# A change to a kernel

A Trainium2 kernel in raw Bass. Each change is traced through the code before it is run; then its result is given, and at the end why.

## The inputs

From the reference program:

~~~python
D_MODEL = 1024
BATCH = 1
SEQ = 1024
DEPTH = 1
DEC_BATCH = 8
DEC_SEQ = 1
PAST_LEN = 2048
PAGE_SIZE = 128
HEAD_DIM = 64
RET_WIDTH = D_MODEL // 2
RET_HEADS = RET_WIDTH // HEAD_DIM
NSA_WIDTH = D_MODEL - RET_WIDTH
NSA_HEADS = NSA_WIDTH // HEAD_DIM
NSA_KV_HEADS = 2
NSA_GROUP = NSA_HEADS // NSA_KV_HEADS
KV_WIDTH = NSA_KV_HEADS * HEAD_DIM
MIX_WIDTH = RET_WIDTH + NSA_WIDTH
N_BRANCH = 3
IN_SPLITS = (RET_WIDTH, RET_WIDTH, RET_WIDTH, RET_WIDTH, NSA_WIDTH,
             KV_WIDTH, KV_WIDTH, KV_WIDTH, KV_WIDTH, KV_WIDTH, KV_WIDTH,
             NSA_HEADS * N_BRANCH)
IN_WIDTH = 4 * RET_WIDTH + NSA_WIDTH + 6 * KV_WIDTH + NSA_HEADS * N_BRANCH
D_FF = 4 * D_MODEL
CMP_BLOCK = 64
CMP_HIDDEN = HEAD_DIM
N_SELECT = 16
WINDOW = 512
Q_BLOCK = 128
RET_CHUNK = 128
ROPE_BASE = 10000.0
EPS = 1e-6
NEG = -1e30
SCALE = HEAD_DIM ** -0.5
kernel_name = 'hymba_retnet_nsa_step'
~~~

The reference program's inputs, by name, type and shape:

~~~text
x_prompt: float32 [1, 1024, 1024]
x_sample: float32 [8, 1, 1024]
state_ret: float32 [1, 8, 8, 64, 64]
cache_cmp_k: float32 [1, 160, 128, 2, 64]
cache_cmp_v: float32 [1, 160, 128, 2, 64]
cache_sel_k: float32 [1, 160, 128, 2, 64]
cache_sel_v: float32 [1, 160, 128, 2, 64]
cache_win_k: float32 [1, 8, 512, 2, 64]
cache_win_v: float32 [1, 8, 512, 2, 64]
page_table: int32 [8, 16]
ln_pre_mix: float32 [1, 1024]
w_in: float32 [1, 1024, 3352]
ret_gn_w: float32 [1, 512]
cmp_pos_k: float32 [1, 64, 64]
cmp_w1_k: float32 [1, 64, 64, 64]
cmp_w2_k: float32 [1, 64, 64]
cmp_pos_v: float32 [1, 64, 64]
cmp_w1_v: float32 [1, 64, 64, 64]
cmp_w2_v: float32 [1, 64, 64]
w_o: float32 [1, 1024, 1024]
ln_post_mix: float32 [1, 1024]
ln_pre_ffn: float32 [1, 1024]
w_up: float32 [1, 1024, 4096]
w_down: float32 [1, 4096, 1024]
ln_post_ffn: float32 [1, 1024]
~~~

## The kernel

This version passes the check below. Parts that the changes do not touch are left out, as marked.

~~~python
import math
from contextlib import ExitStack
import numpy as np
import concourse.bass as bass
from concourse import mybir
ALU = mybir.AluOpType
ACT = mybir.ActivationFunctionType
AX = mybir.AxisListType
F32 = mybir.dt.float32
F32R = mybir.dt.float32r
BF16 = mybir.dt.bfloat16
I32 = mybir.dt.int32
P = 128
D_MODEL, SEQ, DEC = 1024, 1024, 8
HD = 64
RH, NH, G, R = 8, 8, 2, 4
PAST, PAGE, WIN = 2048, 128, 512
# ... lines 18 to 23 left out
TOK = SEQ + DEC
# ... lines 25 to 32 left out
CP = 40
_COLS = [("ident", P), ("perm", P), ("center", P), ("ones", P), ("causal", P), ("winlow", P),
         ("cos", TOK), ("sin", TOK), ("inner", RH * P), ("qdec", 4 * P), ("kdec", RH), ("cdec", 4),
         ("gamma", 4), ("cmpbias", NB * CP), ("cmpvalid", NB * CP),
         ("headmean2", 2)]
_DEC_COLS = [("ownblocks", DEC * G * NBLK), ("ownrow", DEC), ("earlier", NBLK * NBLK), ("headrows", ROWS)]
def _places(columns):
    at, o = {}, 0
    for name, width in columns:
        at[name] = (o, o + width)
        o += width
    return at, o
CO, CW = _places(_COLS)
DO, DW = _places(_DEC_COLS)
def constants():
    main, decoded = np.zeros((P, CW), np.float32), np.zeros((ROWS, DW), np.float32)
    def put(name, a):
        a = np.asarray(a, np.float32)
        c, (lo, hi) = (main, CO[name]) if name in CO else (decoded, DO[name])
        c[:a.shape[0], lo:hi] = a.reshape(a.shape[0], hi - lo)
# ... lines 53 to 78 left out
    place = np.arange(CP)
# ... lines 80 to 83 left out
    row = np.arange(ROWS)
    own = row[:, None] // R == np.arange(DEC * G)[None, :]
# ... lines 86 to 88 left out
    put("earlier", np.broadcast_to(nu[None, None, :] < nu[None, :, None], (ROWS, NBLK, NBLK)))
    put("ownrow", row[:, None] // NH == np.arange(DEC)[None, :])
    put("headrows", row[:, None] // R == row[None, :] // R)
# ... lines 92 to 111 left out
class Memory:
    def __init__(self, nc):
# ... lines 114 to 121 left out
        self.ident_bf = self.place("ident_bf", [P, P], BF16, o + 1280)
        self.causal_bf = self.place("causal_bf", [P, P], BF16, o + 1536)
# ... lines 124 to 134 left out
        self.hi = self.place("act_hi", [P, KT, TOK], F32R, o)
        self.lo = self.place("act_lo", [P, KT, TOK], F32R, o + KT * T1)
        o += 70208
        self.N = o
        self.nqT = self.place("nqT", [P, 4, TOK], F32, o)
# ... lines 140 to 148 left out
        lo = (base + CO["cos"][0] * 4 + 31) // 32 * 32
        self.kcsT = self.place("cmp_kT_decoded", [HD, 4 * P], F32, lo)
        self.kcpT = self.place("cmp_kT_prompt", [P, G, CP], F32, lo + 2048)
        self.vcs = self.place("cmp_v_decoded", [P, 4, P], F32, lo + 2400 - 32)
        self.vcp = self.place("cmp_v_prompt", [CP, P], F32, lo + 4416)
        self.tables = lo
# ... lines 155 to 160 left out
    def c(self, name, rows=P):
        lo, hi = CO[name]
        return self.const[0:rows, lo:hi]
# ... lines 164 to 170 left out
class Stream:
    def __init__(self, ctx, m, ps, x_hi=None, x_lo=None):
        self.m, self.ps = m, ps
        self.x_hi, self.x_lo = x_hi or m.hi, x_lo or m.lo
# ... lines 175 to 197 left out
    def multiply_chunk(self, pe, n, t):
# ... lines 199 to 202 left out
        cols = slice(t * TN, (t + 1) * TN)
        matmul3(pe, self.ps[:, t, 0:TN], self.m.whi[n % 2], self.m.wlo[n % 2], self.x_hi[:, :, cols],
                self.x_lo[:, :, cols]).then_inc(self.tile_done, 1)
    def multiply(self, pe, n, slot, x_hi=None, x_lo=None):
# ... lines 207 to 209 left out
        for t in range(3):
            pe.wait_ge(self.bank_free, n * 3 + (t + 1))
            cols = slice(t * TN, (t + 1) * TN)
# ... lines 213 to 215 left out
    def tiles(self, eng, n):
        for t in range(3):
            eng.wait_ge(self.tile_done, n * 3 + (6 + t + 1))
            yield t, slice(t * TN, (t + 1) * TN), self.ps[:, t, 0:TN]
    def evacuated(self, n, t):
        return n * 3 + (3 + t + 1)
def stage_prepare(nc, m, ps, io):
    with Stage(nc, "prep") as ctx:
# ... lines 224 to 235 left out
        sums = m.small[:, 0:NB + 1]
        rstd = m.small[:, 16:16 + NB + 1]
        units = [(kt, h) for h in range(3) for kt in range(KT)]
        def span(h):
            return (slice(0, 512), slice(512, 1024), slice(SEQ, TOK))[h]
# ... lines 241 to 261 left out
        def _(act):
# ... lines 263 to 277 left out
            for u, (kt, h) in enumerate(units):
                act.wait_ge(turned, u + 1)
                cols = span(h)
                act.activation(m.hi[:, kt, cols], ps[:, u % 6, 0:cols.stop - cols.start], ACT.Copy,
                               scale=m.lnT[:, kt:kt + 1]).then_inc(hi_done, 1)
        @block.vector
        def _(dve):
            for h in range(2):
                part = slice(4 * h, 4 * h + 4)
# ... lines 287 to 299 left out
            for u, (kt, h) in enumerate(units):
                dve.wait_ge(hi_done, u + 1)
                cols = span(h)
                dve.scalar_tensor_tensor(m.lo[:, kt, cols], ps[:, u % 6, 0:cols.stop - cols.start],
                                         m.lnT[:, kt:kt + 1], m.hi[:, kt, cols].bitcast(F32),
                                         ALU.mult, ALU.subtract).then_inc(lo_done, 1)
            dve.wait_ge(const_loaded, 16)
            for dst, name in ((m.ident_bf, "ident"), (m.causal_bf, "causal"), (m.winlow_bf, "winlow")):
# ... lines 308 to 326 left out
def stage_project(nc, m, ps, io):
    with Stage(nc, "proj") as ctx:
# ... lines 329 to 332 left out
        qT = [m.place(f"ret_qT{i}", [P, TOK], F32, at) for i, at in enumerate(sets)]
        kT = [m.place(f"ret_kT{i}", [P, TOK], F32, at + T1) for i, at in enumerate(sets)]
        vT = [m.place(f"ret_vT{i}", [P, TOK], F32, at + 2 * T1) for i, at in enumerate(sets)]
        sq = [m.place(f"ret_squares{i}", [P, TOK], F32, at + T1) for i, at in enumerate(sets)]
# ... lines 337 to 373 left out
        def chunk(t):
            return slice(t * TN, (t + 1) * TN)
# ... lines 376 to 383 left out
        def _(pe):
# ... lines 385 to 421 left out
            def scores(j, pair):
                if pair:
                    pe.wait_ge(scores_masked, 4 * j + pair)
                for b in range(2):
                    cols = slice((2 * pair + b) * P, (2 * pair + b + 1) * P)
                    for h in range(2):
                        rows = slice(h * HD, (h + 1) * HD)
                        last = pe.matmul(ps[:, 3 + h, b * P:(b + 1) * P], kT[j % 2][rows, cols], qT[j % 2][rows, cols], start=True, stop=True)
                last.then_inc(scores_made, 1)
            def dec_out(j):
                pe.wait_ge(state_made, 8 * j + 8)
                for b in range(DEC):
                    for h in range(2):
                        rows = slice(h * HD, (h + 1) * HD)
# ... lines 436 to 438 left out
            def outputs(j, pair):
# ... lines 440 to 444 left out
                for b in range(2):
                    i = 2 * pair + b
                    for h in range(2):
                        rows = slice(h * HD, (h + 1) * HD)
# ... lines 449 to 526 left out
        def _(act):
# ... lines 528 to 531 left out
            for turn, slot in slots:
# ... lines 533 to 535 left out
                if turn == 4:
                    evacuate(n, t, m.nqT[:, n - NQ0, :], scale=SCALE)
# ... lines 538 to 547 left out
                elif slot == 1:
# ... lines 549 to 551 left out
                    for h in range(2):
                        cols = slice(h * HD, (h + 1) * HD)
# ... lines 554 to 566 left out
                elif slot == 11:
# ... lines 568 to 570 left out
                    for e, (part, wide) in enumerate(((rs[:, 0:2 * NB], vT[j % 2][:, 0:SEQ].rearrange("p (a f) -> p a f", f=HD)),
                                                      (rs[0:DEC, 2 * NB:], kv_dec[:, 0, :].rearrange("p (a f) -> p a f", f=HD)))):
                        act.wait_ge(rstd_ready, 2 * j + e + 1)
                        act.activation(wide, part.unsqueeze(2).broadcast_to(list(wide.shape)), ACT.Copy).then_inc(rstd_wide, 1)
# ... lines 575 to 584 left out
        def _(dve):
# ... lines 586 to 597 left out
            def decay_q(j):
# ... lines 599 to 601 left out
                dve.tensor_tensor(qd[:].rearrange("p (b n) -> p b n", n=P), qT[j % 2][:, 0:SEQ].rearrange("p (b n) -> p b n", n=P),
                                  m.c("qdec")[:, j * P:(j + 1) * P].unsqueeze(1).broadcast_to([P, NB, P]),
                                  ALU.mult).then_inc(q_decayed, 1)
            def make_diag(j):
                dve.wait_ge(dec_copied, j + 1)
                dve.tensor_tensor(v_diag[:], kv_dec[:, 1:2, :].broadcast_to([DEC, DEC, P]),
                                  m.c("ident")[0:DEC, 0:DEC].unsqueeze(2).broadcast_to([DEC, DEC, P]),
# ... lines 609 to 622 left out
            def make_dec_state(j):
                dve.wait_ge(state_loaded, 32 * j + 32)
                dve.wait_ge(outer_made, j + 1)
                for h in range(2):
                    rows = slice(h * HD, (h + 1) * HD)
                    dve.scalar_tensor_tensor(s_new[rows], s_in[rows], m.c("gamma")[rows, j:j + 1],
                                             blocks(ps[rows, 3:5, :])[:, :, rows], ALU.mult, ALU.add).then_inc(dec_state, 1)
            def mask(j, pair):
# ... lines 631 to 633 left out
                dve.tensor_tensor(aT[pair % 2][:], ps[:, 3:5, 0:2 * P].rearrange("p a (b n) -> p a b n", n=P),
                                  m.c("inner")[:, j * 2 * P:(j + 1) * 2 * P].rearrange("p (a n) -> p a n", n=P).unsqueeze(2)
                                  .broadcast_to([P, 2, 2, P]), ALU.mult).then_inc(scores_masked, 1)
# ... lines 637 to 650 left out
            def norm(j):
                dve.wait_ge(rstd_turned, j + 1)
                dve.wait_ge(gated, 3 * j + 3)
                for cols, bank in ((slice(SEQ, TOK), 5), (slice(0, 512), 3), (slice(512, SEQ), 4)):
# ... lines 655 to 709 left out
        def _(pool):
            def load_state(j):
                for h in range(2):
                    rows = slice(h * HD, (h + 1) * HD)
                    pool.dma_start(s_in[rows], s_src[2 * j + h].rearrange("d b e -> d b e")).then_inc(state_loaded, 16)
            load_state(0)
            for j in range(4):
                pool.wait_ge(state_made, 8 * j + 8)
                for h in range(2):
                    rows = slice(h * HD, (h + 1) * HD)
                    pool.dma_start(p_dst[2 * j + h], states[rows, NB - 1, rows]).then_inc(state_stored, 16)
                pool.wait_ge(dec_state, 2 * j + 2)
                for h in range(2):
                    rows = slice(h * HD, (h + 1) * HD)
# ... lines 724 to 747 left out
def stage_cache(nc, m, ps, io):
    with Stage(nc, "cache") as ctx:
# ... lines 750 to 768 left out
        A, W = m.A, m.M + 4 * TOK * 4
# ... lines 770 to 779 left out
        bias = m.small[:, 32:34]
# ... lines 781 to 807 left out
        def take(i):
            lo, hi = DO[i]
            return dc[:, lo:hi]
# ... lines 811 to 837 left out
        def wait_loaded(eng, loaded, at, times):
            for who, (_, count) in SHARES.items():
                eng.wait_ge(loaded[who][at], 16 * (count + (who == "pool")) * times)
# ... lines 841 to 868 left out
        def _(pool):
            pool.wait_ge(table_loaded, 16)
            load_round(pool, "pool", 0)
            pool.memset(m.kcpT[:], 0.0).then_inc(zeroed, 1)
# ... lines 873 to 885 left out
        def _(pe):
            def first_product(n):
# ... lines 888 to 898 left out
                for d in range(HD):
                    for h in range(2):
                        rows, to = slice(h * HD, (h + 1) * HD), (h + d) % 2
# ... lines 902 to 904 left out
            def second_product(n):
# ... lines 906 to 911 left out
                for h in range(2):
                    rows = slice(h * HD, (h + 1) * HD)
# ... lines 914 to 924 left out
            def score(n):
# ... lines 926 to 930 left out
                half = slice((c % 2) * ROWS, (c % 2 + 1) * ROWS)
# ... lines 932 to 993 left out
        def _(act):
# ... lines 995 to 998 left out
            for n, (kv, r) in enumerate(rounds):
# ... lines 1000 to 1016 left out
                for h in range(2):
                    src = ps[:, SECOND_BANK[h], :]
                    if kv == 0:
                        act.activation(m.kcsT[0:HD, (2 * r + h) * P:(2 * r + h + 1) * P], src[0:HD, 0:128], ACT.Copy, scale=0.5).then_inc(second_out, 1)
                        if r == 0:
                            for b in range(2):
                                act.activation(m.kcpT[b * HD:(b + 1) * HD, :, 32 * h:32 * h + NB],
# ... lines 1024 to 1030 left out
            act.activation(pc[:], pc[:], ACT.Exp, bias=col[:, 1:2], accum_out=col[:, 2:3]).then_inc(cmp_exp, 1)
# ... lines 1032 to 1040 left out
            act.activation(p[:, 0:PAST + 1], p[:, 0:PAST + 1], ACT.Exp, bias=col[:, 6:7], accum_out=col[:, 8:9]).then_inc(soft_exp, 1)
            act.wait_ge(soft_dve, 11)
            act.activation(p[:, PAST + 1:], p[:, PAST + 1:], ACT.Exp, bias=col[:, 7:8], accum_out=col[:, 9:10]).then_inc(soft_exp, 1)
# ... lines 1044 to 1054 left out
        def _(dve):
# ... lines 1056 to 1058 left out
            def gelu(n):
# ... lines 1060 to 1063 left out
                if r == 0:
                    dve.tensor_tensor(bias[:, kv:kv + 1], own[:, 144:145], other[:, 144:145], ALU.add).then_inc(bias_ready, 1)
                    dve.wait_ge(bias_ready, kv + 1)
                dve.scalar_tensor_tensor(xh[:, 0:w], own[:, 0:w], bias[:, kv:kv + 1], other[:, 0:w], ALU.add, ALU.add).then_inc(hidden_in, 1)
# ... lines 1068 to 1078 left out
            for h in range(NH):
                src = m.nqT[(h % 2) * HD:(h % 2 + 1) * HD, h // 2, SEQ:TOK]
# ... lines 1081 to 1089 left out
            for h in range(NH):
                g = h // R
                src = m.nqT[(h % 2) * HD:(h % 2 + 1) * HD, h // 2, SEQ:TOK]
# ... lines 1093 to 1110 left out
            step.done(dve.tensor_reduce(col[:, 0:1], pc[:], AX.X, ALU.max))
# ... lines 1112 to 1125 left out
            step.done(dve.tensor_reduce(imp[:, 0, :].rearrange("p (h q) -> p h q", h=2),
                                        halves[:].rearrange("p (h b q g) -> p h q b g", h=2, b=4, g=G), AX.XY, ALU.add))
# ... lines 1128 to 1132 left out
            mine = imp[:, 1, :].unsqueeze(2).broadcast_to([ROWS, NBLK, NBLK])
            others = imp[:, 1, :].unsqueeze(1).broadcast_to([ROWS, NBLK, NBLK])
# ... lines 1135 to 1139 left out
            step.done(dve.tensor_tensor(eq[:], eq[:], take("earlier").rearrange("p (i j) -> p i j", j=NBLK), ALU.mult))
# ... lines 1141 to 1145 left out
            step.done(dve.tensor_reduce(imp[:, 2, :], gt[:], AX.X, ALU.add))
# ... lines 1147 to 1153 left out
            for c in (0, 2, 1, 3):
                cols = slice(c * 512, (c + 1) * 512)
# ... lines 1156 to 1158 left out
                soft.done(dve.tensor_tensor(p[:, cols].rearrange("p (q h t) -> p q h t", q=4, h=2),
                                            scores.rearrange("p (q h t) -> p q h t", q=4, h=2),
                                            imp[:, 3, :].rearrange("p (h q) -> p q h", h=2)[:, 4 * c:4 * c + 4].unsqueeze(3)
                                            .broadcast_to([ROWS, 4, 2, CB]), ALU.add))
# ... lines 1163 to 1167 left out
            soft.done(dve.tensor_reduce(col[:, 4:5], p[:, 0:PAST + 1], AX.X, ALU.max))
            soft.fence(dve)
            soft.done(dve.tensor_scalar(col[:, 6:7], col[:, 4:5], -1.0, None, ALU.mult))
            soft.done(dve.tensor_reduce(col[:, 5:6], p[:, PAST + 1:], AX.X, ALU.max))
            soft.fence(dve)
            soft.done(dve.tensor_scalar(col[:, 7:8], col[:, 5:6], -1.0, None, ALU.mult))
            soft.done(dve.tensor_scalar(pc[:], pc[:], gates[:, 0:1], None, ALU.mult))
            for w, cols in enumerate((slice(0, PAST + 1), slice(PAST + 1, PAST + WIN + 2))):
                dve.wait_ge(soft_exp, w + 1)
                soft.done(dve.reciprocal(col[:, 10 + w:11 + w], col[:, 8 + w:9 + w]))
                soft.fence(dve)
                soft.done(dve.tensor_scalar(p[:, cols], p[:, cols], col[:, 10 + w:11 + w], gates[:, 1 + w:2 + w], ALU.mult, ALU.mult))
                soft.fence(dve)
                soft.done(dve.tensor_scalar(pn[:, w, :], take("ownrow"), p[:, cols.stop - 1:cols.stop], None, ALU.mult))
            out = Steps(out_dve)
            for i in range(2):
                dve.wait_ge(odd_out, i + 1)
                out.done(dve.tensor_tensor(o_sum[:, 4 * i:4 * i + 4, :], o_odd[:, 4 * i:4 * i + 4, :],
                                           ps[0:ROWS, 5 + i, :].rearrange("p (b f) -> p b f", f=P), ALU.add))
            out.fence(dve)
            out.done(dve.tensor_tensor(o_sum[:], o_sum[:], take("ownrow").unsqueeze(2).broadcast_to([ROWS, DEC, P]), ALU.mult))
            out.fence(dve)
            out.done(dve.tensor_reduce(o_row[:], o_sum[:].rearrange("p b f -> p f b"), AX.X, ALU.add))
            out.fence(dve)
            out.done(dve.tensor_tensor(o_row[:], o_row[:], ps[0:ROWS, 4, 0:P], ALU.add))
            dve.wait_ge(out_turned, 1)
            for h in range(NH):
                g = h // R
                dve.tensor_copy(m.mixT[(h % 2) * HD:(h % 2 + 1) * HD, 4 + h // 2, SEQ:TOK],
                                ps[g * HD:(g + 1) * HD, 3, h:ROWS:NH]).then_inc(placed, 1)
def stage_attend(nc, m, ps, io):
    with Stage(nc, "att") as ctx:
        s = ctx.semaphore
        casts, sel_scores, win_scores, maxima = s("casts"), s("sel_scores"), s("win_scores"), s("maxima")
        exps, coef, scaled = s("exps"), s("coef"), s("scaled")
        k_hi, k_lo, q_hi, q_lo, half_out = s("k_hi"), s("k_lo"), s("q_hi"), s("q_lo"), s("half_out")
        turned, copied = s("turned"), s("copied")
        cmp_turned, cmp_copied, out_made, out_copied = s("cmp_turned"), s("cmp_copied"), s("out_made"), s("out_copied")
        PW = SEQ + WIN + P + CP
        p = [m.place(f"att_p{i}", [P, PW], F32, m.ring + 6816 * i) for i in range(3)]
        pcm = [m.place(f"att_p_cmp{i}", [P, R, CP], F32, m.ring + 20448 + 640 * i) for i in range(2)]
        col = m.place("att_columns", [P, 3, 12], F32, m.ring + 21728)
        bias_bf = m.place("att_cmp_bias", [P, NB, CP], BF16, m.ring + 21888)
        q_split = [m.place(f"att_q_split{i}", [P, NH // 2, 2, P], F32R, m.A + 57344 + 4096 * i) for i in range(2)]
        half = m.place("att_out_half", [HD, 4, P], F32, m.A + 65536)
        tok = (NB + 1) * P * 4
        o = m.N + 8 * TOK * 4
        sel_hi = m.place("sel_kT_hi", [P, G, SEQ], F32R, o)
        win_hi = m.place("win_kT_hi", [P, G, SEQ], F32R, o + 4 * tok)
        sel_lo = m.place("sel_kT_lo", [P, G, TOK], F32R, m.N + 4 * TOK * 4)
        win_lo = m.place("win_kT_lo", [P, G, TOK], F32R, m.N + 6 * TOK * 4)
        pT = [m.place(f"att_pT{i}", [P, 13, R, P], F32, m.A + 26624 * i) for i in range(2)]
        pcT = [m.place(f"att_p_cmpT{i}", [CP, R, P], F32, m.A + 53248 + 2048 * i) for i in range(2)]
        steps = [(i, g, r) for i in range(NB) for g in range(G) for r in range(R)]
        KW = WIN // P + 1
        def window(i):
            return max(0, i - KW + 1), i + 1
        groups, first_group = [], []
        for k, (i, g, r) in enumerate(steps):
            n = i + 1 + min(i + 1, KW)
            first_group.append(len(groups))
            groups += [(k, a, min(a + 4, n)) for a in range(0, n, 4)]
        first_group.append(len(groups))
        def block_cols(i, a):
            return slice(a * P, (a + 1) * P) if a <= i else slice(SEQ + (a - i - 1) * P, SEQ + (a - i) * P)
        block = ctx.enter_context(nc.Block())
        @block.tensor
        def _(pe):
            def keys(bank, g, a, w, hi, lo, q):
                for n, k in enumerate((hi, lo)):
                    if w == P:
                        last = pe.matmul(ps[:, bank, 0:2 * P].rearrange("p (a n) -> p a n", n=P), q,
                                         k[:, g, a:a + P].unsqueeze(1).broadcast_to([P, 2, P]), start=(n == 0), stop=(n == 1))
                    else:
                        last = pe.matmul(ps[:, bank, 0:w], q, k[:, g, a:a + w], start=(n == 0), stop=(n == 1))
                return last
            def sel_keys(k):
                i, g, r = steps[k]
                h = g * R + r
                q = q_split[i % 2][:, h // 2, h % 2, :]
                if g == 0 and r == 0:
                    pe.wait_ge(q_lo, 2 * i + 2)
                if k:
                    pe.wait_ge(exps, 3 * k - 2)
                for a in range(0, (i + 1) * P, 512):
# ... lines 1253 to 1258 stand in the diff
                q = q_split[i % 2][:, h // 2, h % 2, :]
                if k:
# ... lines 1261 to 1278 stand in the diff
                for n in range(first_group[k], first_group[k + 1]):
                    _, a, b = groups[n]
                    if n >= 2:
                        pe.wait_ge(copied, n - 1)
                    for x in range(a, b):
                        last = pe.transpose(ps[:, 4 + n % 2, (x - a) * P:(x - a + 1) * P], p[k % 3][:, block_cols(i, x)], m.c("ident"))
                    last.then_inc(turned, 1)
                if r == R - 1:
                    grp = k // R
                    if grp >= 2:
                        pe.wait_ge(out_copied, 2 * (grp - 1))
                    for x in range(R):
                        last = pe.transpose(ps[0:CP, 6 + grp % 2, x * P:(x + 1) * P], pcm[grp % 2][:, x, :], m.c("ident"))
                    last.then_inc(cmp_turned, 1)
            def output(grp, part):
                i, g, _ = steps[grp * R]
                n = i + 1 + min(i + 1, KW)
                lo, _ = window(i)
                if part == 0:
                    pe.wait_ge(copied, first_group[(grp + 1) * R])
                    pe.wait_ge(cmp_copied, grp + 1)
                rows = slice(g * HD, (g + 1) * HD)
                out = [ps[e * HD:(e + 1) * HD, 6 + grp % 2, :] for e in range(2)]
                pairs = (n + 2) // 2
                first, end = 2 * (pairs * part // 4), min(2 * (pairs * (part + 1) // 4), n + 1)
                for y in range(first, end):
                    if y == 0:
                        last = pe.matmul(out[1], m.vcp[:, rows], pcT[grp % 2][:], start=True, stop=False)
                    else:
                        x = y - 1
                        v = m.sv_tok[:, x, rows] if x <= i else m.wv_tok[:, lo + x - i - 1, rows]
                        last = pe.matmul(out[x % 2], v, pT[grp % 2][:, x, :, :], start=(x == 0), stop=(x >= n - 2))
                if part == 3:
                    last.then_inc(out_made, 1)
            pe.wait_ge(casts, 1)
            pe.wait_ge(k_lo, 2)
            for k in range(len(steps) + 6):
                if k < len(steps):
                    sel_keys(k)
                if 2 <= k < len(steps) + 2:
                    turn(k - 2)
                if k < len(steps):
                    other_keys(k)
                if k >= R + 2:
                    output((k - 2) // R - 1, (k - 2) % R)
        @block.scalar
        def _(act):
            def split_q(i):
                for e in range(2):
                    rows = slice(e * HD, (e + 1) * HD)
                    act.activation(q_split[i % 2][rows, :, e, :], m.nqT[rows, :, i * P:(i + 1) * P], ACT.Copy).then_inc(q_hi, 1)
            act.activation(sel_hi[:], m.selkT[:, :, 0:SEQ], ACT.Copy).then_inc(k_hi, 1)
            act.activation(win_hi[:], m.winkT[:, :, 0:SEQ], ACT.Copy).then_inc(k_hi, 1)
            split_q(0)
            for k in range(len(steps) + 2):
                if k % 8 == 2 and k // 8 + 1 < NB:
                    split_q(k // 8 + 1)
                if k >= 2:
                    t = k - 2
                    for n in range(first_group[t], first_group[t + 1]):
                        _, a, b = groups[n]
                        act.wait_ge(turned, n + 1)
                        if t % R == 0 and t // R >= 2:
                            act.wait_ge(out_made, t // R - 1)
                        act.activation(pT[(t // R) % 2][:, a:b, t % R, :],
                                       ps[:, 4 + n % 2, 0:(b - a) * P].rearrange("p (a n) -> p a n", n=P), ACT.Copy).then_inc(copied, 1)
                    if t % R == R - 1:
                        grp = t // R
                        act.wait_ge(cmp_turned, grp + 1)
                        act.activation(pcT[grp % 2][:], ps[0:CP, 6 + grp % 2, :].rearrange("p (a n) -> p a n", n=P), ACT.Copy).then_inc(cmp_copied, 1)
                if k < len(steps):
                    i, g, r = steps[k]
                    grp = k // R
                    if k >= 3:
                        act.wait_ge(turned, first_group[k - 2])
                    if k >= 2 * R and r == 0:
                        act.wait_ge(cmp_turned, grp - 1)
                    c = col[:, k % 3, :]
                    act.wait_ge(maxima, 3 * k + 1)
                    w = (i + 1) * P
                    act.activation(p[k % 3][:, 0:w], ps[:, 0:2, :].rearrange("p a n -> p (a n)")[:, 0:w], ACT.Exp,
                                   bias=c[:, 1:2], accum_out=c[:, 4:5]).then_inc(exps, 1)
                    act.wait_ge(maxima, 3 * k + 3)
# ... lines 1362 to 1368 stand in the diff
            def split_q(i):
                for e in range(2):
                    rows, other = slice(e * HD, (e + 1) * HD), slice((1 - e) * HD, (2 - e) * HD)
                    dve.wait_ge(q_hi, 2 * i + e + 1)
                    dve.tensor_tensor(q_split[i % 2][other, :, e, :], m.nqT[rows, :, i * P:(i + 1) * P],
                                      q_split[i % 2][rows, :, e, :].bitcast(F32), ALU.subtract).then_inc(q_lo, 1)
            def add_halves(grp):
                i, g, _ = steps[grp * R]
                dve.wait_ge(out_made, grp + 1)
                if grp:
                    dve.wait_ge(out_copied, 2 * grp)
                dve.tensor_copy(half[:], ps[HD:P, 6 + grp % 2, :].rearrange("p (a n) -> p a n", n=P)).then_inc(half_out, 1)
                dve.wait_ge(half_out, grp + 1)
                for e in range(2):
                    dve.tensor_tensor(m.mixT[e * HD:(e + 1) * HD, 4 + 2 * g:6 + 2 * g, i * P:(i + 1) * P],
                                      ps[0:HD, 6 + grp % 2, :].rearrange("p (a e n) -> p e a n", e=2, n=P)[:, e],
                                      half[:].rearrange("p (a e) n -> p e a n", e=2)[:, e], ALU.add).then_inc(out_copied, 1)
            dve.tensor_copy(bias_bf[:], m.c("cmpbias").rearrange("p (a n) -> p a n", n=CP)).then_inc(casts, 1)
            for n, (k, hi, lo) in enumerate(((m.selkT, sel_hi, sel_lo), (m.winkT, win_hi, win_lo))):
                dve.wait_ge(k_hi, n + 1)
                dve.tensor_tensor(lo[:, :, 0:SEQ], k[:, :, 0:SEQ], hi[:].bitcast(F32), ALU.subtract).then_inc(k_lo, 1)
            split_q(0)
            for k in range(len(steps) + 2):
                if k < len(steps):
                    i, g, r = steps[k]
                    c = col[:, k % 3, :]
                    dve.wait_ge(sel_scores, k + 1)
                    if k >= 3:
                        dve.wait_ge(scaled, 3 * (k - 2))
                    dve.tensor_reduce(c[:, 1:2], ps[:, 0:2, :].rearrange("p a n -> p (a n)")[:, 0:(i + 1) * P], AX.X, ALU.max, negate=True).then_inc(maxima, 1)
                if 1 <= k <= len(steps):
                    t = k - 1
                    i, g, r = steps[t]
                    h = g * R + r
                    c = col[:, t % 3, :]
                    dve.wait_ge(exps, 3 * (t + 1))
                    dve.reciprocal(c[:, 6:9], c[:, 3:6]).then_inc(coef, 1)
                    dve.wait_ge(coef, 2 * t + 1)
                    dve.tensor_tensor(c[:, 9:12], c[:, 6:9], m.gate_tok[:, i, 3 * h:3 * h + 3], ALU.mult).then_inc(coef, 1)
                    dve.wait_ge(coef, 2 * t + 2)
                    w = (i + 1) * P
                    dve.tensor_scalar(p[t % 3][:, 0:w], p[t % 3][:, 0:w], c[:, 10:11], None, ALU.mult).then_inc(scaled, 1)
                    w = min(i + 1, KW) * P
                    dve.tensor_scalar(p[t % 3][:, SEQ:SEQ + w], p[t % 3][:, SEQ:SEQ + w], c[:, 11:12], None, ALU.mult).then_inc(scaled, 1)
                    pc = pcm[(t // R) % 2][:, r, :]
                    dve.scalar_tensor_tensor(pc, pc, c[:, 9:10], m.c("cmpvalid")[:, i * CP:(i + 1) * CP], ALU.mult, ALU.mult).then_inc(scaled, 1)
                if k % 8 == 3 and k // 8 + 1 < NB:
                    split_q(k // 8 + 1)
                if k < len(steps):
                    i, g, r = steps[k]
# ... lines 1419 to 1425 stand in the diff
            add_halves(len(steps) // R - 1)
def rstd_tiles(m, ps, bank, acc, rep, sums_in, spread, mean_in, root, ready):
    def pe_part(pe):
        for t in range(3):
            sums_in(pe, t)
            pe.matmul(ps[:, bank + t, 0:TN], m.c("ones"), acc[:, t * TN:(t + 1) * TN], start=True, stop=True).then_inc(spread, 1)
    def dve_part(dve):
        for t in range(3):
            dve.wait_ge(spread, t + 1)
            dve.tensor_scalar(rep[:, t * TN:(t + 1) * TN], ps[:, bank + t, 0:TN], 1.0 / D_MODEL, EPS, ALU.mult,
                              ALU.add).then_inc(mean_in, 1)
        for t in range(3):
            dve.wait_ge(root, t + 1)
            dve.reciprocal(rep[:, t * TN:(t + 1) * TN], rep[:, t * TN:(t + 1) * TN]).then_inc(ready, 1)
    def act_part(act):
        for t in range(3):
            act.wait_ge(mean_in, t + 1)
            act.activation(rep[:, t * TN:(t + 1) * TN], rep[:, t * TN:(t + 1) * TN], ACT.Sqrt).then_inc(root, 1)
    return pe_part, act_part, dve_part
def stage_mix(nc, m, ps, io, h_rows):
    with Stage(nc, "mix") as ctx:
        s = ctx.semaphore
        w = Stream(ctx, m, ps)
        mix_hi, mix_lo = s("mix_hi"), s("mix_lo")
        x_loaded, xs_loaded = s("x_loaded"), s("xs_loaded")
        squared, summed = s("squared"), s("summed")
        spread1, mean1, root1, ready1 = s("spread1"), s("mean1"), s("root1"), s("ready1")
        x_turned, normed, h_ready, h_squared, h_summed = s("x_turned"), s("normed"), s("h_ready"), s("h_squared"), s("h_summed")
        cleared, n_hi, n_lo, h_stored = s("cleared"), s("n_hi"), s("n_lo"), s("h_stored")
        hT = m.place("mixed_then_h", [P, KT, TOK], F32, m.M)
        x = m.place("x_rows_again", [P, NB, D_MODEL], F32, m.N)
        xs = m.place("x_decoded_again", [DEC, D_MODEL], F32, m.N + 32768)
        o = m.N + 36864
        acc = m.place("square_sums", [P, TOK], F32, o)
        rep = m.place("rstd_everywhere", [P, TOK], F32, o + 4128)
        sq = [m.place(f"squares{i}", [P, TN], F32, o + 8256 + 1376 * i) for i in range(3)]
        acc2 = m.h_squares = m.place("h_square_sums", [P, TOK], F32, o + 12384)
        tmp = [m.place(f"h_squares{i}", [P, 512], F32, o + 16512 + 2048 * i) for i in range(3)]
        src = io["w_o"][0].rearrange("(kt p) n -> p kt n", p=P)
        units = [(kt, h) for h in (2, 0, 1) for kt in range(KT)]
        CH = KT
        def span(h):
            return (slice(0, 512), slice(512, 1024), slice(SEQ, TOK))[h]
        pe_rstd1, act_rstd1, dve_rstd1 = rstd_tiles(m, ps, 3, acc, rep, lambda pe, t: pe.wait_ge(summed, 3 * KT + 3),
                                                    spread1, mean1, root1, ready1)
        block = ctx.enter_context(nc.Block())
        @block.sync
        def _(sp):
            with sp.Fori(0, CH // 2) as i:
                for t in range(2):
                    w.load(sp, i * 2 + t, t, src[:, :, bass.ds(i * (2 * P) + t * P, P)])
            for kt in range(KT):
                sp.wait_ge(h_ready, 2 * KT + kt + 1)
                sp.dma_start(h_rows[:, kt], hT[:, kt, :]).then_inc(h_stored, 16)
            sp.wait_ge(h_stored, 16 * KT)
        @block.tensor
        def _(pe):
            w.start(pe)
            pe.wait_ge(mix_lo, KT)
            with pe.Fori(0, CH // 2) as i:
                for t in range(2):
                    w.multiply(pe, i * 2 + t, t)
            pe_rstd1(pe)
            pe.wait_ge(x_loaded, 16)
            pe.wait_ge(xs_loaded, 16)
            for u, (kt, h) in enumerate(units):
                if u >= 2:
                    pe.wait_ge(h_ready, u - 1)
                if h < 2:
                    for i in range(4):
                        last = pe.transpose(ps[:, 6 + u % 2, i * P:(i + 1) * P], x[:, 4 * h + i, kt * P:(kt + 1) * P], m.c("ident"))
                else:
                    last = pe.transpose(ps[:, 6 + u % 2, 0:DEC], xs[:, kt * P:(kt + 1) * P], m.c("ident")[0:DEC, 0:DEC])
                last.then_inc(x_turned, 1)
        @block.gpsimd
        def _(pool):
            pool.wait_ge(w.lo_ready, 4)
            pool.dma_start(x[:], io["x_prompt"][0].rearrange("(t p) d -> p t d", p=P)).then_inc(x_loaded, 16)
            pool.dma_start(xs[:], io["x_sample"][:, 0, :]).then_inc(xs_loaded, 16)
            pool.memset(acc2[:], 0.0).then_inc(cleared, 1)
# ... lines 1506 to 1513 left out
        def _(act):
            for kt in range(KT):
                act.activation(m.hi[:, kt, :], m.mixT[:, kt, :], ACT.Copy).then_inc(mix_hi, 1)
# ... lines 1517 to 1532 left out
            for u, (kt, h) in enumerate(units):
                cols = span(h)
                act.wait_ge(h_ready, u + 1)
                act.activation(m.hi[:, kt, cols], hT[:, kt, cols], ACT.Copy, scale=m.lnT[:, 16 + kt:17 + kt]).then_inc(n_hi, 1)
# ... lines 1537 to 1540 left out
        def _(dve):
            w.start_loads(dve)
            dve.sem_inc(summed, 3)
            for kt in range(KT):
                dve.wait_ge(mix_hi, kt + 1)
                dve.tensor_tensor(m.lo[:, kt, :], m.mixT[:, kt, :], m.hi[:, kt, :].bitcast(F32), ALU.subtract).then_inc(mix_lo, 1)
            w.reduce_lo(dve, 0, 0, 0)
            def add_squares(n):
                for t in range(3):
                    cols = slice(t * TN, (t + 1) * TN)
# ... lines 1551 to 1565 left out
            def reduce_h(u):
# ... lines 1567 to 1569 left out
                dve.scalar_tensor_tensor(m.lo[:, kt, cols], hT[:, kt, cols], m.lnT[:, 16 + kt:17 + kt],
                                         m.hi[:, kt, cols].bitcast(F32), ALU.mult, ALU.subtract).then_inc(n_lo, 1)
# ... lines 1572 to 1581 left out
def stage_mlp(nc, m, ps, io, h_rows):
    with Stage(nc, "mlp") as ctx:
# ... lines 1584 to 1639 left out
        def _(act):
            w.round_hi(act, 0, 0, 0)
            act_rstd(act)
            def up_chunk(q, i, t):
                w.round_hi(act, n_up(q, i, t + 1), 1 - t, q * 8 + (i + t))
                for x in range(3):
                    cols = slice(x * TN, (x + 1) * TN)
# ... lines 1647 to 1652 left out
            def down_chunk(q, i, t, last):
                if not last:
                    w.round_hi(act, n_down(q, i, t + 1), 1 - t, q * 8 + (i + (4 + t)))
                if isinstance(q, int):
                    for x in range(3):
                        act.wait_ge(w.bank_free, n_down(q, i, t) * 3 + (3 + x + 1))
                        act.wait_ge(y_summed, i * 6 + (3 * t + x + 1))
                        act.activation(f[x][:], tile_of(y, i, t, slice(x * TN, (x + 1) * TN)), ACT.Square).then_inc(y_squared, 1)
# ... lines 1661 to 1679 left out
        def _(dve):
# ... lines 1681 to 1686 left out
            def up_chunk(q, i, t):
                w.reduce_lo(dve, n_up(q, i, t + 1), 1 - t, q * 8 + (i + t))
                for x in range(4):
# ... lines 1690 to 1692 left out
                    if x:
                        cols = slice((x - 1) * TN, x * TN)
# ... lines 1695 to 1705 left out
def stage_out(nc, m, ps, io):
    with Stage(nc, "out") as ctx:
# ... lines 1708 to 1713 left out
        rows = m.place("y_rows", [P, NB, D_MODEL], F32, m.M)
# ... lines 1715 to 1717 left out
        HALVES = (slice(0, SEQ // 2), slice(SEQ // 2, TOK))
# ... lines 1719 to 1755 left out
        def _(pe):
            pe_rstd(pe)
            for u, (b, c) in enumerate(units):
# ... lines 1759 to 1761 left out
                cols = slice(b * P, (b + 1) * P) if b < NB else slice(SEQ, TOK)
# ... lines 1763 to 1770 left out
        ps = ctx.enter_context(nc.psum_tensor("psum", [P, 8, 512], F32))
# ... lines 1772 to 1809 left out
~~~

## The check

Each version is built for the chip and then run in the instruction-level simulator with its race detector on. The run must end, and the outputs must be finite and agree with the reference within bounds. A version can fail by a data race, a semaphore race, a deadlock, NaN or inf, wrong values, a read of memory that it has not written, or a refusal by the build. The simulator fills memory that was never written with NaN and refuses most reads of bytes that still belong to an earlier tile.

## Change 1, to the kernel above

~~~diff
--- before.py
+++ after.py
@@ -1253,6 +1253,14 @@
                     keys(a // 512, g, a, min(512, (i + 1) * P - a), sel_hi, sel_lo, q)
                 pe.matmul(ps[:, i // 4, (i % 4) * P:(i % 4 + 1) * P], m.ident_bf[:], m.causal_bf[:], start=False, stop=True,
                           skip_group_check=True).then_inc(sel_scores, 1)
+            def group_blocks(i, g):
+                for x in range(R):
+                    h = g * R + x
+                    rows = slice((h % 2) * HD, (h % 2 + 1) * HD)
+                    pe.matmul(ps[:, 3, 256 + x * CP:256 + (x + 1) * CP], m.nqT[rows, h // 2, i * P:(i + 1) * P], m.kcpT[rows, g, :],
+                              start=(i < KW - 1 and x == 0), stop=True, skip_group_check=True)
+                return pe.matmul(ps[:, 3, 256:256 + R * CP].rearrange("p (a n) -> p a n", n=CP), m.ident_bf[:],
+                                 bias_bf[:, i, :].unsqueeze(1).broadcast_to([P, R, CP]), start=False, stop=True, skip_group_check=True)
             def other_keys(k):
                 i, g, r = steps[k]
                 h = g * R + r
@@ -1261,18 +1269,16 @@
                     pe.wait_ge(exps, 3 * k)
                 lo, hi = window(i)
                 for a in range(lo, hi, 4):
-                    keys(2 + (a - lo) // 4, g, a * P, min(hi - a, 4) * P, win_hi, win_lo, q)
+                    last = keys(2 + (a - lo) // 4, g, a * P, min(hi - a, 4) * P, win_hi, win_lo, q)
                     if a == lo and i >= KW - 1:
                         pe.matmul(ps[:, 2, 0:P], m.ident_bf[:], m.winlow_bf[:], start=False, stop=True, skip_group_check=True)
                     if a + 4 >= hi:
                         at = hi - 1 - lo
-                        pe.matmul(ps[:, 2 + at // 4, (at % 4) * P:(at % 4 + 1) * P], m.ident_bf[:], m.causal_bf[:],
+                        last = pe.matmul(ps[:, 2 + at // 4, (at % 4) * P:(at % 4 + 1) * P], m.ident_bf[:], m.causal_bf[:],
                                   start=False, stop=True, skip_group_check=True)
-                rows = slice((h % 2) * HD, (h % 2 + 1) * HD)
-                pe.matmul(ps[:, 3, 256:256 + CP], m.nqT[rows, h // 2, i * P:(i + 1) * P], m.kcpT[rows, g, :],
-                          start=(i < KW - 1), stop=True, skip_group_check=True)
-                pe.matmul(ps[:, 3, 256:256 + CP], m.ident_bf[:], bias_bf[:, i, :], start=False, stop=True,
-                          skip_group_check=True).then_inc(win_scores, 1)
+                if r == 0:
+                    last = group_blocks(i, g)
+                last.then_inc(win_scores, 1)
             def turn(k):
                 i, g, r = steps[k]
                 pe.wait_ge(scaled, 3 * (k + 1))
@@ -1362,7 +1368,7 @@
                     w = min(i + 1, KW) * P
                     act.activation(p[k % 3][:, SEQ:SEQ + w], ps[:, 2:4, :].rearrange("p a n -> p (a n)")[:, 0:w], ACT.Exp,
                                    bias=c[:, 2:3], accum_out=c[:, 5:6]).then_inc(exps, 1)
-                    act.activation(pcm[grp % 2][:, r, :], ps[:, 3, 256:256 + CP], ACT.Exp, bias=c[:, 0:1],
+                    act.activation(pcm[grp % 2][:, r, :], ps[:, 3, 256 + r * CP:256 + (r + 1) * CP], ACT.Exp, bias=c[:, 0:1],
                                    accum_out=c[:, 3:4]).then_inc(exps, 1)
         @block.vector
         def _(dve):
@@ -1419,7 +1425,7 @@
                     c = col[:, k % 3, :]
                     dve.wait_ge(win_scores, k + 1)
                     dve.tensor_reduce(c[:, 2:3], ps[:, 2:4, :].rearrange("p a n -> p (a n)")[:, 0:min(i + 1, KW) * P], AX.X, ALU.max, negate=True).then_inc(maxima, 1)
-                    dve.tensor_reduce(c[:, 0:1], ps[:, 3, 256:256 + CP], AX.X, ALU.max, negate=True).then_inc(maxima, 1)
+                    dve.tensor_reduce(c[:, 0:1], ps[:, 3, 256 + r * CP:256 + (r + 1) * CP], AX.X, ALU.max, negate=True).then_inc(maxima, 1)
                 if k % R == 2 and k >= 2 * R + 2:
                     add_halves(k // R - 2)
             add_halves(len(steps) // R - 2)
~~~

### Trace

1. The diff, hunk by hunk.
- Hunk 1 adds `group_blocks(i, g)`: four TensorE matmuls into `ps[:, 3, 256 + x * CP:256 + (x + 1) * CP]` from `m.nqT[rows, h // 2, ...]` and `m.kcpT[rows, g, :]`, then one bias matmul over `256:256 + R * CP` with `bias_bf` broadcast to `[P, R, CP]`.
- Hunk 2 drops the two per-head matmuls into bank 3, keeps `last`, calls `group_blocks` at `r == 0`, and moves the `win_scores` increment to `last`.
- Hunk 3 moves the ScalarE Exp source to `256 + r * CP:256 + (r + 1) * CP` of bank 3.
- Hunk 4 moves the VectorE max source to the same columns.

2. Columns. CP = 40 and R = 4, so x = 0..3 writes 256:296, 296:336, 336:376, 376:416, inside the 512 columns of the bank. KW = 512 // 128 + 1 = 5. For i = 0..3 the window has at most four blocks, all in bank 2. For i = 4..7, `hi - lo` = 5, and the second trip, a = lo + 4, has w = P and writes `ps[:, 3, 0:2 * P]`. The window stops at 256, exactly where the new region begins. The window readers take 640 columns at most, which is bank 3 columns 0:128.

3. Semaphore counts. `win_scores` rises once per k: at r = 0 on the bias matmul, at r = 1..3 on the causal matmul, which runs on the trip with `a + 4 >= hi` (i = 0: a = 0, 4 >= 1; i = 7: a = 7, 11 >= 8). The Trainium skill (TensorE: Matmul & The Clock Gate) states that matmuls start and end in program order, so `dve.wait_ge(win_scores, k + 1)` covers every matmul issued up to step k. The counts of `exps` and `maxima` stay at three per step.

4. Can `group_blocks` overwrite columns the previous group still reads? At k = 4, TensorE waits `exps >= 12`. The twelfth increment is the compressed Exp of step 3, reading 376:416. That Exp follows `act.wait_ge(maxima, 3 * k + 3)`, so the VectorE reads of step 3 are also complete. At k = 60 the wait is 180, the last Exp of step 59. The wait `3 * k` closes this.

5. Do the later steps of a group read data that is still valid? Step k = 1 reads 296:336, written in step 0; `win_scores >= 2` implies step 0's matmuls. At i >= 4, steps r = 1..3 run `keys` with `start=(n == 0)` into bank 3 columns 0:256. The Trainium skill (PSUM — Partial Sum Buffer) states that such a matmul clears the written-bits of the whole bank and leaves the data, so 256:416 stays readable. Those TensorE writes follow `exps >= 3 * k` and precede `win_scores`, so no other engine is in bank 3 meanwhile.

6. Accumulation flags. For i < 4, x = 0 has `start=True`, writes 128 partitions and clears the bank's bits in all four quadrants. Then x = 1, 2, 3 have `start=False`, find clear bits on their own columns and overwrite. The bias matmul finds bits set on 256:416 and adds. For i >= 4 all four have `start=False`; the first matmul of `keys` into bank 3 in the same step cleared the bits, and only 0:256 were set again, so the four overwrite. Both cases yield score plus bias per head.

7. Operands. `bias_bf[:, i, :].unsqueeze(1).broadcast_to([P, R, CP])` is a bf16 moving operand with a zero step on a later dimension, 160 columns in all, against an output of matching shape `[P, 4, 40]`. It is written by `dve.tensor_copy(bias_bf[:], ...)` and guarded by `pe.wait_ge(casts, 1)`. `m.nqT` and `m.kcpT` come from earlier stages; the reads cover h = 0..3 for g = 0 and 4..7 for g = 1, the same elements the removed lines read over four steps. Nothing new is allocated.

8. Neighbours on TensorE inside `group_blocks`. For g = 0:
- x = 0, h = 0: rows 0:64, columns 256:296.
- x = 1, h = 1: rows 64:128, columns 296:336.
- x = 2, h = 2: rows 0:64, columns 336:376.
- x = 3, h = 3: rows 64:128, columns 376:416.
Each matmul contracts over 64 partitions, and the operands' start partition fixes the row position in the array. The loop therefore alternates between row tile 0 and row tile 64, and every output covers all 128 partitions of bank 3.

9. Is anything ordering x = 0 against x = 1? The loop body is a single `pe.matmul` with no `then_inc` and no `wait_ge`. Program order of start and end does not keep them apart, since matmuls on distinct row groups run concurrently in the array. The Trainium skill (PSUM — Partial Sum Buffer) states that different row tiles may not access the same bank at the same time, that software must synchronise them, and that two such writes into one bank and quadrant raise the collision error from four fp32 columns per matmul upward. These write 40 columns each. Disjoint columns give no protection, because the rule is per bank and quadrant.

10. What did the removed lines do? Each step issued one 64-row matmul into bank 3, between 128-row matmuls (`m.causal_bf` before, the bias after). The next 64-row matmul, on the other row tile, came only after `pe.wait_ge(exps, 3 * k)`, which depends on `win_scores` of the previous step and so on completion of that write. That wait separated the two row tiles. It now runs once before the whole group and no longer falls between them. Where `scores` alternates 64-row halves back to back, it sends them to `ps[:, 3 + h, ...]`, one bank per half; `group_blocks` sends both halves to bank 3.

11. Remaining places. The Exp destination `pcm[grp % 2][:, r, :]` and the columns of `col` are untouched, and their waits are unchanged. No wait was added, so no new cycle arises. At k = 0 bank 3 columns 256:416 are all written before VectorE reads 256:296.

12. Weighing. Counts, flags, values and cross-engine order close in steps 2 to 7. One fault stands: the unsynchronised writes from row tiles 0 and 64 into bank 3. It is met at k = 0, between x = 0 and x = 1, on every schedule, and again at each `r == 0`. The forecast is a PSUM bank conflict, reported as a data race; a pass remains possible only if the detector treats TensorE queue order as sufficient for this pair.

Verdict before the run: it fails with a data race (chance of passing: 22 in 100).

### Result

The version failed with a data race.

~~~text
PsumBankConflict: PSUM bank conflict (core 0): PE WRITE(psum) and the earlier PE WRITE(psum) both use PSUM bank 3, partitions 0-31, and nothing orders them: the earlier instruction is PE instruction #3490 and engine PE is only synchronized with PE instructions through #3483. PSUM collision: two Tensor Engine matmuls from different row tiles (stationary operands at SBUF partitions 0 and 64, tiling mode 64x128) write the same PSUM bank quadrant (partitions 0-127 and 0-127) without ordering. The PE array runs different row tiles of one tiling mode concurrently; on trn2 this is NRT error 1004 (PSUM_COLLISION) at 4 or more fp32 columns per matmul and silently wrong sums at 1-2 columns.
Prior Instruction I-9570 :  PE Matmult out=[dt.float32@psum_set+1792:[[4096, 128], [1, 40]]] in=[dt.float32@cmp_kT_prompt_75_set:[[80, 64], [1, 40]], dt.float32@nqT_65_set:[[4128, 64], [1, 128]]] start_tensor_calc=True stop_tensor_calc=True tile_size=(64, 128) tile_position=(0, 0) 
Current Instruction I-9571 :  PE Matmult out=[dt.float32@psum_set+1832:[[4096, 128], [1, 40]]] in=[dt.float32@cmp_kT_prompt_75_set+5120:[[80, 64], [1, 40]], dt.float32@nqT_65_set+264192:[[4128, 64], [1, 128]]] start_tensor_calc=False stop_tensor_calc=True tile_size=(64, 128) tile_position=(64, 0) 
~~~

## Trying a fix

Step 9 found this fault. PE #3490 is x = 0 on row tile 0; its successor, x = 1 on row tile 64, shares bank 3. The loop in `group_blocks` needs a completion wait between row tiles; grouping even heads first makes one enough.

~~~diff
--- before.py
+++ after.py
@@ -1200,4 +1200,5 @@
         s = ctx.semaphore
         casts, sel_scores, win_scores, maxima = s("casts"), s("sel_scores"), s("win_scores"), s("maxima")
+        even_blocks = s("even_blocks")
         exps, coef, scaled = s("exps"), s("coef"), s("scaled")
         k_hi, k_lo, q_hi, q_lo, half_out = s("k_hi"), s("k_lo"), s("q_hi"), s("q_lo"), s("half_out")
@@ -1255,9 +1256,13 @@
                           skip_group_check=True).then_inc(sel_scores, 1)
             def group_blocks(i, g):
-                for x in range(R):
+                for x in (0, 2, 1, 3):
                     h = g * R + x
                     rows = slice((h % 2) * HD, (h % 2 + 1) * HD)
-                    pe.matmul(ps[:, 3, 256 + x * CP:256 + (x + 1) * CP], m.nqT[rows, h // 2, i * P:(i + 1) * P], m.kcpT[rows, g, :],
-                              start=(i < KW - 1 and x == 0), stop=True, skip_group_check=True)
+                    if x == 1:
+                        pe.wait_ge(even_blocks, i * G + g + 1)
+                    last = pe.matmul(ps[:, 3, 256 + x * CP:256 + (x + 1) * CP], m.nqT[rows, h // 2, i * P:(i + 1) * P], m.kcpT[rows, g, :],
+                                     start=(i < KW - 1 and x == 0), stop=True, skip_group_check=True)
+                    if x == 2:
+                        last.then_inc(even_blocks, 1)
                 return pe.matmul(ps[:, 3, 256:256 + R * CP].rearrange("p (a n) -> p a n", n=CP), m.ident_bf[:],
                                  bias_bf[:, i, :].unsqueeze(1).broadcast_to([P, R, CP]), start=False, stop=True, skip_group_check=True)
~~~

Heads 0 and 2 share row tile 0, heads 1 and 3 row tile 64. The wait on x = 2 completes both even writes before x = 1; `exps` separates groups. The count rises once per group, so `i * G + g + 1` is met by an increment already issued, without deadlock. x = 0 still comes first and clears the bank. The remaining risk is one more semaphore, or a fault in the reused columns hidden so far; a pass is likely. Chance of passing: 88 in 100.

The patched version passed the check.

The pass confirms that the missing order between row tiles was the fault; the patched version was not run on a chip. The patch cures it and keeps the batching, giving up the overlap between even and odd heads. "x = 0 still comes first and clears the bank" holds for i < 4; from i = 4 the first `keys` matmul into bank 3 clears it.

## Why change 1 failed

The Trainium skill (PSUM — Partial Sum Buffer) gives the deciding rule: software must order writes from different row tiles into one bank and quadrant. A chip would meet the fault too, since error 1004 is raised from four fp32 columns per matmul. Before the change, each step issued one 64-row matmul, and `pe.wait_ge(exps, 3 * k)` separated consecutive ones.

The trace in hindsight. Steps 8 and 9 decided it. The result settles the doubt of step 12: the detector does not accept TensorE queue order for this pair. The recurrence "at each `r == 0`" follows from the code; the failing run's report covers the first pair alone. The columns and flags of steps 2 and 6 and the cross-engine waits of steps 3 to 5 stand in the patched version, which issues x = 2 before x = 1 and adds one wait. Step 7 rested partly on left-out lines for the writers of `m.nqT` and `m.kcpT`. The trace named no second fault, and the patched version's run showed none.

To carry over. When matmuls on operand slices of fewer than 128 partitions are issued back to back, list each one's start partition, PSUM bank and output quadrants. Two row tiles of one tiling mode writing one bank and quadrant need an order between them, such as a wait on the earlier one's completion, or separate banks, or operands spanning all 128 rows; disjoint columns do not help.
